# A change to a kernel

A Trainium2 kernel in Tile. Each change is traced through the code before it is run; then its result is given, and at the end why.

## The inputs

From the reference program:

~~~python
D_MODEL = 1024
BATCH = 1
SEQ = 1024
DEPTH = 1
DEC_BATCH = 1
DEC_SEQ = 64
PAST_LEN = 1024
CHUNK = 64
EPS = 1e-6
NEG_INF = -1e30
RET_HEADS = 4
RET_DK = 256
RET_DV = D_MODEL // RET_HEADS
ROPE_BASE = 10000.0
SWA_HEADS = 16
SWA_KV_HEADS = 2
SWA_GROUP = SWA_HEADS // SWA_KV_HEADS
SWA_HD = 64
WINDOW = 128
WIN_CHUNKS = WINDOW // CHUNK
REL_BUCKETS = 32
REL_MAX_DIST = 128
N_MEM = 256
MEM_HEADS = 4
MEM_HD = D_MODEL // MEM_HEADS
D_FF = -(-(8 * D_MODEL) // (3 * 256)) * 256
SPLIT_SIZES = (RET_HEADS * RET_DK, RET_HEADS * RET_DK, RET_HEADS * RET_DV, RET_HEADS * RET_DV,
               SWA_HEADS * SWA_HD, SWA_KV_HEADS * SWA_HD, SWA_KV_HEADS * SWA_HD, D_MODEL, D_MODEL)
SPLIT_OFFS = tuple(int(o) for o in np.cumsum(SPLIT_SIZES)[:-1])
D_IN = sum(SPLIT_SIZES)
kernel_name = 'hybrid_retention_swa_stream_step'
~~~

The reference program's inputs, by name, type and shape:

~~~text
x_prompt: float32 [1, 1024, 1024]
x_sample: float32 [1, 64, 1024]
cache_ret_state: float32 [1, 1, 4, 256, 256]
cache_swa_k: float32 [1, 1, 128, 2, 64]
cache_swa_v: float32 [1, 1, 128, 2, 64]
cache_mem_k: float32 [1, 1, 256, 4, 256]
cache_mem_v: float32 [1, 1, 256, 4, 256]
mem_prompt: float32 [1, 256, 1024]
rel_bias: float32 [32, 16]
g_attn: float32 [1, 1024]
w_in: float32 [1, 1024, 7424]
w_ret_out: float32 [1, 1024, 1024]
w_swa_out: float32 [1, 1024, 1024]
w_mix_out: float32 [1, 1024, 1024]
swa_sinks: float32 [1, 16]
g_cross: float32 [1, 1024]
g_mem: float32 [1, 1024]
w_cq: float32 [1, 1024, 1024]
w_mk: float32 [1, 1024, 1024]
w_mv: float32 [1, 1024, 1024]
w_co: float32 [1, 1024, 1024]
g_ffn: float32 [1, 1024]
w_gate: float32 [1, 1024, 2816]
w_up: float32 [1, 1024, 2816]
w_down: float32 [1, 2816, 1024]
g_final: float32 [1024]
~~~

## The kernel

This version passes the check below. Parts that the changes do not touch are left out, as marked.

~~~python
import math
from contextlib import ExitStack, contextmanager
import numpy as np
import concourse.bacc as bacc
import concourse.bass as bass
import concourse.tile as tile
from concourse import mybir
from concourse.bass_utils import run_bass_kernel_spmd
F32 = mybir.dt.float32
F32R = mybir.dt.float32r
AF = mybir.ActivationFunctionType
ALU = mybir.AluOpType
# ... lines 13 to 15 left out
P = 128
D = 1024
KT = D // P
SEQ = 1024
SMP = 64
T = SEQ + SMP
CH = ((0, 384), (384, 384), (768, 320))
CQ = ((0, 256), (256, 256), (512, 256), (768, 320))
BLK = 256
# ... lines 25 to 34 left out
HALF = T // 2
HC = HALF // 2
OPS = ("B11", "T1", "T2", "B21", "T3", "B22", "T4", "B12")
def shape_constants():
    f32 = np.float32
    half = 128
# ... lines 41 to 90 left out
class Kernel:
    def __init__(self, nc, tc, io, decay):
        self.nc, self.tc, self.io, self.decay = nc, tc, io, decay
        self.later = []
        self.refill = None
    def load(self, out, in_):
        return self.nc.sync.dma_start(out, in_).ins
    def store(self, out, in_):
        self.nc.sync.dma_start(out, in_)
    def split(self, src, hi, lo):
        self.last_cast = self.nc.scalar.copy(hi, src).ins
        return self.nc.vector.tensor_tensor(out=lo, in0=src, in1=hi.bitcast(F32), op=ALU.subtract).ins
    def unit(self, src, blocks, width=P, room=None):
        return self.unit_parts(self.unit_raw(src, blocks, width, room), blocks, width)
    def unit_raw(self, src, blocks, width=P, room=None):
        raw = room() if room else self.wp.tile([P, 1024], F32, tag="raw", bufs=2, name="raw")
        self.loaded = self.load(raw[:, :blocks * width].rearrange("p (a b) -> p a b", b=width), src)
        return raw
    def unit_parts(self, raw, blocks, width=P):
        parts, per = [], 512 // width
        for a in range(0, blocks, per):
            w = min(per, blocks - a) * width
            q = self.new_op()
            self.split(raw[:, a * width:a * width + w], q[:, 0, :w], q[:, 1, :w])
            parts += [(q[:, 0, i:i + width], q[:, 1, i:i + width]) for i in range(0, w, width)]
        return parts
    def new_op(self):
        return self.wp.tile([P, 2, 512], F32R, tag="wq", bufs=self.wbufs, name="wq")
    def mm3(self, ps, wh, wl, xh, xl, start, stop):
        mm = self.nc.tensor.matmul
        mm(ps, wh, xh, start=start, stop=False)
        mm(ps, wh, xl, start=False, stop=False)
        self.last_mm = mm(ps, wl, xh, start=False, stop=stop).ins
    def dense(self, unit, xs, c0, n):
        ps = self.dense_psum()
        nk = len(xs)
        for k in range(nk):
            self.mm3(ps[:, :n], *unit[k], xs[k][:, 0, c0:c0 + n], xs[k][:, 1, c0:c0 + n], k == 0, k == nk - 1)
# ... lines 129 to 134 left out
    def weight_ops(self, raws, n=512, skip=()):
        nc = self.nc
        half = [[raws[i][:, j * n:(j + 1) * n] for j in range(2)] for i in range(2)]
        (a11, a12), (a21, a22) = half
        add, sub = ALU.add, ALU.subtract
        w = {}
        def put(name, src):
            if name in skip:
                return
            q = w[name] = self.new_op()
            self.split(src, q[:, 0, :n], q[:, 1, :n])
# ... lines 146 to 159 left out
        return self.ps.tile([P, 2, 512], F32, tag="q", name="pq")
    def multiply(self, ps, w, xs, first=True, last=True):
        mm = self.nc.tensor.matmul
        for k, x in enumerate(xs):
            ks = slice(k * P, (k + 1) * P)
            start, stop = first and k == 0, last and k == len(xs) - 1
            for c in range(2):
                cs = slice(c * HC, (c + 1) * HC)
                mm(ps[:, c, :HC], w[:, 0, ks], x[:, 0, cs], start=start, stop=False)
                mm(ps[:, c, :HC], w[:, 0, ks], x[:, 1, cs], start=False, stop=False)
            for c in range(2):
                self.last_mm = mm(ps[:, c, :HC], w[:, 1, ks], x[:, 0, c * HC:(c + 1) * HC], start=False, stop=stop).ins
        return ps[:, :, :HC]
    def product(self, w, x, name, operand):
        ps = self.multiply(self.bank_pair(), w[name], x[operand])
        if self.refill is not None:
            self.refill(operand)
        return ps
    def plain_weights(self, raws, n=512):
        w = {}
        for j in range(2):
            for i in range(2):
                q = w[i, j] = self.new_op()
                self.split(raws[i][:, j * n:(j + 1) * n], q[:, 0, :n], q[:, 1, :n])
        return w
    def plain(self, w, x, emit, early=None):
        ps = {}
# ... lines 187 to 192 left out
        if early is not None:
            with self.tc.issue_after(self.last_mm):
                early()
        out = [part(i, 0, 1) for i in range(2)]
        out.append(part(0, 1, 1))
        with self.tc.issue_after(self.last_mm):
# ... lines 199 to 203 left out
    def strassen(self, w, x, emit, part=False):
# ... lines 205 to 207 left out
        ps = self.product(w, x, "P1", "B11")
        self.run_later()
        nc.scalar.copy(u1, ps)
# ... lines 211 to 213 left out
        ps = self.product(w, x, "P7", "T3")
# ... lines 215 to 218 left out
    def gained(self, dst, c0, n, src, g, k):
        nc = self.nc
        hi, lo = dst[:, 0, c0:c0 + n], dst[:, 1, c0:c0 + n]
        nc.scalar.mul(hi, src, g[:, k:k + 1])
        nc.vector.scalar_tensor_tensor(lo, src, g[:, k:k + 1], hi.bitcast(F32), ALU.mult, ALU.subtract)
    def add_square(self, acc, src, first, pool, n):
        nc = self.nc
        if first:
# ... lines 227 to 231 left out
    def rsqrt(self, out, ps, count, root=None, times=None):
        with self.tc.high_priority():
            self.rsqrt_steps(out, ps, count, root, times)
    def rsqrt_steps(self, out, ps, count, root, times):
# ... lines 236 to 245 left out
        if root is not None:
            nc.vector.tensor_tensor(out=root, in0=v, in1=out, op=ALU.mult)
        if times is not None:
            self.last_step = nc.vector.tensor_tensor(out=out, in0=out, in1=times, op=ALU.mult).ins
    def token_rstd(self, r, squares, spans, count, root=None, times=None):
        ps = self.norm_psum("pt")
        pv = ps[:, :2 * len(spans)].rearrange("p (t two) -> p t two", two=2)
        for i, (a, w) in enumerate(spans):
            for j, sq in enumerate(squares):
# ... lines 255 to 265 left out
    def spread(self, out, r):
# ... lines 267 to 270 left out
        for i, (a, w) in enumerate(spans):
            nc.tensor.matmul(pb[:, a:a + w], r[:, i:i + 1].broadcast_to([P, P]), self.ident, start=True, stop=True)
        nc.scalar.copy(out, pb[:, :n])
    def run(self):
        nc, tc, io = self.nc, self.tc, self.io
        with ExitStack() as ctx:
            cp = ctx.enter_context(tc.tile_pool(name="const", bufs=1, reuse_waits="tile"))
            self.np = ctx.enter_context(tc.tile_pool(name="norm", bufs=1, reuse_waits="tile"))
            dp = ctx.enter_context(tc.tile_pool(name="scratch", bufs=1, reuse_waits="tile", space=DRAM))
# ... lines 280 to 282 left out
            self.load(self.gains, io["g_all"])
# ... lines 284 to 286 left out
            self.root = cp.tile([P, len(CH), 3], F32, name="root")
# ... lines 288 to 296 left out
            self.d_swa = dp.tile([KT, P, T], F32, name="d_swa")
            self.d_gate = [dp.tile([KT, P, T], F32, name=f"d_gate{i}") for i in range(3)]
            self.d_mix = dp.tile([KT, P, T], F32, name="d_mix")
            self.d_h = [dp.tile([KT, P, T], F32, name=f"d_h{i}") for i in range(2)]
            self.d_op = dp.tile([len(OPS), FT // 2, P, HALF], F32, name="d_op")
            self.d_rb = dp.tile([16, 64 * 256], F32, name="d_rb")
            self.d_qkv = dp.tile([3, KT, P, T], F32, name="d_qkv")
            self.d_skv = dp.tile([2, P, T], F32, name="d_skv")
            self.d_sq = dp.tile([NPAIR // 2, P, 17, 2, 64], F32, name="d_sq")
            with ExitStack() as sctx:
                self.rings = [Ring(sctx.enter_context(tc.tile_pool(name=f"ring{i}", bufs=1, reuse_waits="tile", side="right")))
                              for i in range(2)]
                self.mem = sctx.enter_context(ExitStack())
# ... lines 310 to 316 stand in the diff
                rp = sctx.enter_context(tc.tile_pool(name="rf", bufs=1, reuse_waits="tile", side="right"))
                self.rstd_f = rp.tile([P, T], F32, name="rstd_f")
                self.temp = sctx.enter_context(ExitStack())
                self.new_b12(self.temp, side="right")
                self.cross_out_phase()
                self.ffn_phase()
    def weights(self, bufs):
        self.left.close()
        self.wbufs = bufs
        self.wp = self.left.enter_context(self.tc.tile_pool(name="weights", bufs=2, reuse_waits="tile"))
    def sums_pool(self, ctx):
        self.fp = ctx.enter_context(self.tc.tile_pool(name="fa", bufs=1, reuse_waits="tile"))
    @contextmanager
    def plain_psum(self, **where):
        with ExitStack() as ctx:
            pd = ctx.enter_context(self.tc.tile_pool(name="pd", bufs=3, reuse_waits="tile", space=PSUM, **where))
            self.dense_psum = lambda: pd.tile([P, 512], F32, tag="d", name="pd")
            yield
    def new_b12(self, ctx, **where):
        bp = ctx.enter_context(self.tc.tile_pool(name="b12", bufs=1, reuse_waits="tile", **where))
        self.b12 = bp.tile([P, 4, 2, HALF], F32R, name="b12")
    def busy(self, count):
        ps = self.bank_pair()[:, 0, :P]
        for i in range(count):
            self.last_mm = self.nc.tensor.matmul(ps, self.ones, self.ones, start=True, stop=True).ins
    def start_phase(self, ctx):
        nc, tc, io = self.nc, self.tc, self.io
# ... lines 344 to 351 left out
        raws = [self.wp.tile([P, 1024], F32, tag="raw", bufs=2, name="raw") for i in range(2)]
        def columns(j):
            for i in range(2):
                self.load(raws[i][:, j * 512:(j + 1) * 512].rearrange("p (k m) -> p k m", m=P), io["w_v"][i][:, 4 * j:4 * j + 4])
        def pieces(k0, t):
            hs = slice(t * HALF, (t + 1) * HALF)
            for k in range(k0, k0 + 4):
                x = xr()
                self.load(x, io["xT"][k, :, hs])
                nc.scalar.mul(self.xg[k][:, hs], x, g[:, k:k + 1])
        for n, (k0, t) in enumerate(((0, 0), (0, 1), (4, 0), (4, 1))):
            pieces(k0, t)
# ... lines 364 to 367 left out
        self.load(self.ident, io["c_ident"])
# ... lines 369 to 371 left out
    def token_squares(self):
        nc, tags = self.nc, ("kt", "vb", "ss", "st")
        for t in range(2):
            hs = slice(t * HALF, (t + 1) * HALF)
            for k in range(KT):
                x = self.ra.tile([P, HALF], F32, tag=tags[k % 4], bufs=1, name="xsq")
                self.load(x, self.io["xT"][k, :, hs])
# ... lines 379 to 384 left out
        ps = self.norm_psum("pt")
# ... lines 386 to 391 left out
    def spread_roots(self):
        for c0, n in ((0, 512), (512, 512), (1024, SMP)):
# ... lines 394 to 398 left out
            self.nc.scalar.copy(self.rstd[:, c0:c0 + n], pb[:, :n])
    def memory_phase(self, mp):
        nc, tc, io = self.nc, self.tc, self.io
        g_mem = self.gains[:, 4, :]
        mr = self.mem.enter_context(tc.tile_pool(name="mr", bufs=1, reuse_waits="tile", side="right"))
# ... lines 404 to 407 left out
        for k in range(KT):
            x = mp.tile([P, NMEM], F32, tag="mraw", bufs=2, name="mraw")
            self.load(x, io["memT"][:, k, :])
# ... lines 411 to 416 left out
            if k % 2:
                yield
        self.token_rstd(self.mtok, [macc], self.spans(NMEM), D)
        yield
        self.spread(macc, self.mtok)
        for m in range(KT):
            ps = self.dense(self.unit(io["w_mk"][m], KT, room=room), ms, 0, NMEM)
            o = out()
            nc.vector.tensor_tensor(out=o, in0=ps, in1=macc, op=ALU.mult)
            self.store(self.d_mk[m // 2, :, m % 2, :], o)
            self.store(io["o_mk"][m], o)
            yield
        for h in range(H):
            us = [self.unit(io["w_mv"][h, i], 4, 256, room) for i in range(2)]
            if h == H - 1:
                self.first_units = us
                yield
                return
            for t in range(2):
# ... lines 436 to 441 left out
                self.store(self.d_mv[h, :, t, :], o)
                self.store(io["o_mv"][t * P:(t + 1) * P, h * 256:(h + 1) * 256], o)
            yield
    def bias_table(self):
        nc, io = self.nc, self.io
# ... lines 447 to 449 left out
        self.load(table, io["rel_bias"])
        self.load(onehot, io["c_onehot"])
# ... lines 452 to 454 left out
        self.store(self.d_rb.rearrange("h (i c) -> h i c", c=256), rb.unsqueeze(1).broadcast_to([16, 64, 256]))
        row = self.np.tile([1, 16], F32, tag="row", bufs=1, name="row")
        self.load(row, io["sinks"])
        ps = self.norm_psum("ps")
# ... lines 459 to 462 left out
    def project_phase(self):
        nc, tc, io = self.nc, self.tc, self.io
        with ExitStack() as ctx:
# ... lines 466 to 472 left out
            first = self.start_phase(sctx)
            stage = self.early
            count = [0]
            half = lambda t: slice(t * HALF, (t + 1) * HALF)
# ... lines 477 to 480 left out
            def taken(ps, sb):
                o = staged()
                if sb is None:
                    nc.scalar.copy(o, ps)
# ... lines 485 to 487 left out
            def project(w, put, act=None, other=None):
                def emit(i, t, ps, sb):
                    o = taken(ps, sb)
                    (nc.vector if act is not None else nc.gpsimd).tensor_tensor(
                        out=o, in0=o, in1=self.rstd[:, half(t)], op=ALU.mult)
                    if act is not None:
                        nc.scalar.activation(o, o, act)
                    if other is not None:
                        r = op.tile([P, HALF], F32, tag="other", bufs=4, name="other")
                        self.load(r, other(i)[:, half(t)])
                        nc.gpsimd.tensor_tensor(out=o, in0=o, in1=r, op=ALU.mult)
                    put(i, t, o)
                cast = self.last_cast
                self.strassen(w, self.ops, emit)
                return cast
            def rotated(w, h, j):
                done = {}
                def emit(i, t, ps, sb):
# ... lines 506 to 509 left out
                    cos, sin = (rope[:, i, half(t)] for i in range(2))
# ... lines 511 to 516 left out
                    nc.gpsimd.tensor_tensor(out=a, in0=a, in1=sb, op=ALU.subtract)
                    nc.gpsimd.tensor_tensor(out=b, in0=b, in1=sa, op=ALU.add)
                    self.store(self.d_qkv[j, 2 * h, :, half(t)], a)
                    self.store(self.d_qkv[j, 2 * h + 1, :, half(t)], b)
                self.strassen(w, self.ops, emit)
            def values(w, h, by=self.strassen):
                def emit(i, t, ps, sb):
                    self.store(self.d_qkv[2, 2 * h + i, :, half(t)], taken(ps, sb))
                by(w, self.ops, emit)
            pair = lambda w, h: self.load_ops([io[w][2 * h + i] for i in range(2)])
            def queries(p):
                def put(i, t, o):
                    d = self.d_sq[p, :, :, i, :]
                    r = lambda x: x.rearrange("p (c q) -> p c q", q=64)
                    if t == 0:
                        self.store(d[:, 0:8, :], r(o[:, :512]))
                        self.store(d[:, 8, 0:32], o[:, 512:])
                    else:
                        self.store(d[:, 8, 32:64], o[:, :32])
                        self.store(d[:, 9:17, :], r(o[:, 32:]))
                return put
            values(first, 0, self.plain)
            first = pair("w_k", 0)
            sctx.close()
            stage, count = self.stage_tiles(), [0]
            with ExitStack() as rctx:
                self.ra = rctx.enter_context(tc.tile_pool(name="ra", bufs=1, reuse_waits="tile"))
                rope = self.ra.tile([P, 2, T], F32, name="rope")
                for t in range(2):
                    self.load(rope[:, :, half(t)], io["c_rope"][:, :, half(t)])
                for h in range(H):
                    rotated(pair("w_k", h) if h else first, h, 1)
                    if h == 0:
                        self.token_squares()
                    rotated(pair("w_q", h), h, 0)
                    if h == 0:
                        self.token_roots()
                        self.retention_setup()
                    else:
                        values(pair("w_v", h), h)
                    if h:
                        project(pair("w_sq", h - 1), queries(h - 1))
                    self.retention(h)
                    if h == 0:
# ... lines 561 to 566 stand in the diff
            op = ctx.enter_context(tc.tile_pool(name="op", bufs=1, reuse_waits="tile"))
# ... lines 568 to 575 stand in the diff
                    store = nc.gpsimd.dma_start if (idx, m) == (2, KT - 2) else nc.scalar.dma_start if idx else self.store
                    put = lambda i, t, o, idx=idx, m=m, store=store: store(self.d_gate[idx][m + i, :, half(t)], o)
                    other = None if idx else lambda i, m=m: self.d_ret[m + i]
                    with tc.issue_after(project(pair(w, m // 2), put, act, other)):
                        for i in range(steps.pop(0)):
                            if (idx, m, i) == (0, 6, 0):
                                with tc.issue_after(self.last_mm):
                                    next(memory)
                            else:
                                next(memory)
            next(memory)
            self.begin_swa()
    def retention_setup(self):
        nc, tab = self.nc, self.tab
        self.load(tab[:, 0], self.io["c_kdec"])
        self.load(tab[:, 1], self.io["c_gdec"])
# ... lines 592 to 608 left out
    def retention(self, h):
        nc, io = self.nc, self.io
# ... lines 611 to 613 left out
        self.load(dm, io["c_dmask"][h])
# ... lines 615 to 617 left out
        pair = lambda tag: ra.tile([P, 2, 2, BLK], F32R, tag=tag, bufs=1, name=tag)
# ... lines 619 to 622 left out
        for b in range(NBLK):
            c0 = b * BLK
            ks, qs, vf = pair("ks"), aside("qs"), new("vf")
            kraw, qraw = ks[:, 1].bitcast(F32), qs[:, 1].bitcast(F32)
            self.load(kraw, src(1, c0, BLK))
            self.load(vf, src(2, c0, BLK))
            self.load(qraw, src(0, c0, BLK))
            pk = self.turned(kraw, BLK)
            kt = pair("kt")
            for jt in range(2):
                kd = self.tok[:, 0, h, 2 * b + jt:2 * b + jt + 1]
                nc.scalar.mul(kt[:, 0, jt, :], pk[:, jt, :], kd)
                nc.vector.scalar_tensor_tensor(kt[:, 1, jt, :], pk[:, jt, :], kd, kt[:, 0, jt, :].bitcast(F32),
                                               ALU.mult, ALU.subtract)
            self.split(kraw, ks[:, 0], ks[:, 1])
            self.split(qraw, qs[:, 0], qs[:, 1])
            pv = self.turned(vf, BLK)
            vb = aside("vb")
            for jt in range(2):
                r = self.rtok[:, 2 * b + jt:2 * b + jt + 1]
                nc.scalar.mul(vb[:, 0, jt, :], pv[:, jt, :], r)
                nc.vector.scalar_tensor_tensor(vb[:, 1, jt, :], pv[:, jt, :], r, vb[:, 0, jt, :].bitcast(F32),
                                               ALU.mult, ALU.subtract)
            pss = self.bank("pss")
            for jt in range(2):
                js = slice(jt * P, (jt + 1) * P)
                for dt in range(2):
                    self.mm3(pss[:, jt, :], ks[:, 0, dt, js], ks[:, 1, dt, js], qs[:, 0, dt, :], qs[:, 1, dt, :],
# ... lines 651 to 653 left out
            for jt, first, a, n in ((0, 0, 0, BLK), (1, P, BLK, BLK - P)):
                nc.vector.scalar_tensor_tensor(sf[:, a:a + n], pss[:, jt, first:], self.rtok[:, 2 * b + jt:2 * b + jt + 1],
                                               dm[:, a:a + n], ALU.mult, ALU.mult)
            self.split(sf, ss[:, 0], ss[:, 1])
# ... lines 658 to 663 left out
            if b == 0:
                state = new("state")
                nc.scalar.copy(state, pkv)
# ... lines 667 to 669 left out
            for it in range(2):
# ... lines 671 to 674 left out
                if b > 0:
                    ts = slice(it * P, (it + 1) * P)
                    for dt in range(2):
                        self.mm3(po[:, it, :], qs[:, 0, dt, ts], qs[:, 1, dt, ts], st[:, 0, dt, :], st[:, 1, dt, :],
                                 False, dt == 1)
            if b < NBLK - 1:
                st = pair("st")
                self.split(state, st[:, 0], st[:, 1])
            self.ret_out(h, po, 2 * b, c0, BLK)
        self.store(io["o_rsp"][h].rearrange("(t p) e -> p t e", p=P), state)
# ... lines 685 to 687 left out
        self.load(s0, io["cstate"][h].rearrange("(t p) e -> p t e", p=P))
        vf = vf[:, :, :SMP]
        for j, x in ((1, kf), (2, vf), (0, qf)):
            self.load(x, src(j, SEQ, SMP))
# ... lines 692 to 709 left out
        self.store(io["o_rss"][h].rearrange("(t p) e -> p t e", p=P), s0)
        self.ret_out(h, po, 8, SEQ, SMP)
    def ret_out(self, h, po, t0, c0, n):
# ... lines 713 to 719 left out
        nc.scalar.copy(o[:w, :nt], po[:w, :nt])
# ... lines 721 to 731 left out
        self.store(self.d_ret[2 * h:2 * h + 2, :, c0:c0 + n].rearrange("t p c -> p t c"), turned[:, :, :n])
    def load_raws(self, srcs):
        raws = []
        for src in srcs:
            raw = self.wp.tile([P, 1024], F32, tag="raw", bufs=2, name="raw")
            self.load(raw.rearrange("p (k m) -> p k m", m=P), src)
            raws.append(raw)
        return raws
    def load_ops(self, srcs):
        return self.weight_ops(self.load_raws(srcs))
# ... lines 742 to 744 left out
    def mix_phase(self):
        with ExitStack() as ctx:
            filler = []
            def fill():
                pieces = self.filler()
                yield []
                yield [pieces] * 6
                count, steps, done = 48 - 10, 2 * 17, 0
                for i in range(steps):
                    goal = count * (i + 1) // steps
                    yield [pieces] * (goal - done)
                    done = goal
                yield [pieces] * 8
            self.swa(ctx, fill())
        self.merge_swa()
    def in_order(self, emit):
        with self.tc.issue_after(self.last_mm):
            return emit()
    def pieces(self, unit, xs, c0, n):
        ps = self.dense_psum()
        nk = len(xs)
        for k in range(nk):
            x = xs[k][:, :, c0:c0 + n]
            self.mm3(ps[:, :n], *unit[k], x[:, 0], x[:, 1], k == 0, k == nk - 1)
            if k == nk // 2 - 1:
                yield
        yield ps[:, :n]
    def swa(self, ctx, fill):
        nc, tc, io = self.nc, self.tc, self.io
        if True:
# ... lines 775 to 780 left out
            def keep():
                for src, o in ((kT, "o_sk"), (vT, "o_sv")):
                    self.store(io[o][0], src[:, SEQ - P:SEQ])
                    self.store(io[o][1], src[:, SEQ + SMP:KC])
            vtok = {}
            def values(lo):
                if lo not in vtok:
                    n = min(P, KC - lo)
                    pt = self.dense_psum()
                    self.last_mm = nc.tensor.transpose(pt[:n, :P], vT[:, lo:lo + n], self.ident).ins
                    vt = vtok[lo] = vts.pop(0)
                    nc.scalar.copy(vt[:n, :], pt[:n, :P])
                return vtok[lo]
            rows = [slice(v * 64, v * 64 + 64) for v in range(2)]
            units = [(v, i) for v in range(2) for i in range(2)]
            halves = [(c, hf) for c in range(17) for hf in range(2)]
# ... lines 797 to 801 left out
            def scores(c, hf):
                ks, j0, nk = keys(c)
# ... lines 804 to 807 left out
                for i in range(2):
                    for v in range(2):
                        self.last_mm = mm(pss[:, v, i * NKEY:i * NKEY + nk], qT[rows[v], 2 * hf + i, c % 4, :],
                                          kT[rows[v], ks:ks + nk], start=True, stop=True).ins
# ... lines 812 to 830 left out
                for v, i in units:
                    nc.scalar.activation(t[:, v, i, :nk], t[:, v, i, :nk], AF.Exp, bias=nm[:, v, i:i + 1],
                                         accum_out=den[:, v, i:i + 1])
                self.marks.append((ready, nc.scalar.activation(es, es, AF.Exp).ins))
# ... lines 835 to 840 left out
            def turn(c, hf):
                ks, j0, nk = keys(c)
                if hf == 0:
                    live[c] = [values(ks + k0) for k0 in range(0, nk, P)]
                t, vt = live.pop((c, hf)), live[c]
                parts = []
                for k0 in range(0, nk, P):
                    n = min(P, nk - k0)
                    pp = pw.tile([P, 512], F32, tag=f"pt{len(parts)}", name="pp")
                    for j, (v, i) in enumerate(units):
                        self.last_mm = nc.tensor.transpose(pp[:n, j * P:(j + 1) * P], t[:, v, i, k0:k0 + n], self.ident).ins
                    pT = sw.tile([P, 512], F32, tag=f"pT{len(parts)}", bufs=2, name="pT")
                    if len(parts) == 0:
                        nc.scalar.copy(pT[:n, :], pp[:n, :])
                    else:
                        nc.vector.tensor_copy(pT[:n, :], pp[:n, :])
                    parts.append((vt[k0 // P], pT, n))
                live[c, hf] = parts
            def weigh(c, hf):
                parts = live.pop((c, hf))
# ... lines 861 to 863 left out
                for j, (val, pT, n) in enumerate(parts):
# ... lines 865 to 873 left out
                if c % 2 == 1 or c == 16:
                    n = 128 if c % 2 == 1 else 64
                    c0 = (c // 2) * P
                    self.store(self.d_swa[:, :, c0:c0 + n].rearrange("m p c -> p m c"),
                               osb.rearrange("p m a q -> p m (a q)")[:, :, :n])
            n = len(halves)
            for i in range(-2, n):
                if i > 0:
                    self.in_order(lambda: weigh(*halves[i - 1]))
                if i + 2 < n:
                    self.in_order(lambda: scores(*halves[i + 2]))
                if i >= 0:
                    self.in_order(lambda: turn(*halves[i]))
                for pieces in next(fill):
                    self.in_order(lambda: next(pieces, None))
                if i == -2:
                    with tc.high_priority(), tc.issue_after(self.last_operand):
                        self.tokens(vT, 1, "cvT")
                if i == 2:
                    with tc.issue_after(self.last_operand):
                        self.load_queries(qTs, 4)
                if i == 8:
                    with tc.issue_after(self.last_operand):
                        keep()
            self.in_order(lambda: weigh(*halves[n - 1]))
            for pieces in next(fill):
                self.in_order(lambda: next(pieces, None))
    def begin_swa(self):
        tc, flat = self.tc, [t.rearrange("p a b -> p (a b)") for t in self.ring_tiles(0, KT, "swin", F32)]
        self.flat, self.kT = flat, flat[0][:, :KC]
        self.bias = flat[2][:, :NPAIR * NKEY].rearrange("p (a b) -> p a b", b=NKEY)
        self.qTs = [t[:, :16 * 2 * 64].rearrange("p (i c e) -> p i c e", i=4, c=4) for t in (flat[1], flat[7])]
        self.lds = [t[:, i * 384:(i + 1) * 384] for t in (flat[3], flat[6]) for i in range(5)]
        with tc.high_priority():
            self.tokens(self.kT, 0, "ckT")
            self.load_queries(self.qTs, 0)
            for e in range(2):
                src = self.d_rb.rearrange("(p e) c -> e c p", e=2)[e, 63:63 + 64 * 255, :]
                src = src.rearrange("(i c) p -> i p c", c=255)[:, :, :NKEY]
# ... lines 913 to 919 stand in the diff
        self.load(dst[:, SEQ + P:], self.d_skv[i, :, SEQ:])
# ... lines 921 to 940 stand in the diff
        self.load(qTs[c // 4 % 2][:, :, :nq, :].rearrange("p i c e -> p i (c e)"), src)
    def ring_tiles(self, i, n, what, dt=F32R):
        return [self.rings[i].tile(f"{what}{k}", dt) for k in range(n)]
    def m_major(self, units, chunks, tail=3, lead=0):
        n = len(units)
        groups = [range(lead)] if lead else []
        groups += [range(m, m + 1) for m in range(lead, n - tail)] + [range(n - tail, n)]
        for ms in groups:
            us = [units[m]() for m in ms]
            for c in chunks:
                for m, u in zip(ms, us):
                    yield m, u, c
    def filler(self):
# ... lines 954 to 959 stand in the diff
                for k in range(KT):
                    x = self.ms[k][:, :, t * P:(t + 1) * P]
                    self.mm3(ps[:, :256], x[:, 0], x[:, 1], *us[k // 4][k % 4], k == 0, k == KT - 1)
                    if k == 3:
                        yield
                o = ld()[:, :256]
                with tc.high_priority():
                    self.values_out = nc.scalar.mul(o, ps[:, :256], self.mtok[:, t:t + 1]).ins
# ... lines 968 to 987 stand in the diff
            bp = ctx.enter_context(tc.tile_pool(name="bq", bufs=2, reuse_waits="tile"))
            pn = ctx.enter_context(tc.tile_pool(name="pnb", bufs=1, reuse_waits="tile", space=PSUM))
            self.norm_psum = lambda name: pn.tile([P, 512], F32, tag="n", name=name)
            ld = lambda: bp.tile([P, 384], F32, tag="ld", bufs=8, name="ld")
            unit = lambda w: [lambda m=m: self.unit(io[w][m], KT) for m in range(KT)]
            swas = self.ring_tiles(0, KT, "swa")
            for c0, n in CH:
                for k in range(KT):
                    a = ld()
                    self.load(a[:, :n], self.d_swa[k, :, c0:c0 + n])
                    self.split(a[:, :n], swas[k][:, 0, c0:c0 + n], swas[k][:, 1, c0:c0 + n])
            mixs = self.ring_tiles(1, KT, "mix")
            for m, u, (c0, n) in self.m_major(unit("w_swa_out"), CH, lead=2):
                g, a = ld(), ld()
                self.load(g[:, :n], self.d_gate[2][m, :, c0:c0 + n])
                self.load(a[:, :n], self.d_mix[m, :, c0:c0 + n])
# ... lines 1004 to 1006 left out
                self.split(a[:, :n], mixs[m][:, 0, c0:c0 + n], mixs[m][:, 1, c0:c0 + n])
            self.xs = self.ring_tiles(0, KT, "xc")
            for m, u, (c0, n) in self.m_major(unit("w_mix_out"), CH):
                x = ld()
                self.load(x[:, :n], io["xT"][m, :, c0:c0 + n])
# ... lines 1012 to 1014 left out
                self.store(self.d_h[0][m, :, c0:c0 + n], x)
# ... lines 1016 to 1018 left out
                if m == KT - 1:
                    root = self.root[:, c0 // 384, :]
                    self.later.append(lambda acc=acc, root=root: self.to_rstd(acc, acc, root=root))
    def cross_phase(self):
        nc, tc, io = self.nc, self.tc, self.io
        mm = nc.tensor.matmul
        with ExitStack() as ctx:
            cp = ctx.enter_context(tc.tile_pool(name="cp", bufs=1, reuse_waits="tile"))
# ... lines 1027 to 1030 left out
            def small_softmax(ps, rows, units, p):
                nm = cp.tile([P, 2], F32, tag="nm", bufs=2, name="cnm")
                den = cp.tile([P, 2], F32, tag="den", bufs=2, name="cden")
                nc.vector.tensor_reduce(nm[:rows, :units], ps[:rows, :units, :], AX.X, ALU.max)
                nc.vector.tensor_scalar(nm[:rows, :units], nm[:rows, :units], -1.0 / 16, None, ALU.mult)
                for i in range(units):
                    nc.scalar.activation(p[:rows, i, :], ps[:rows, i, :], AF.Exp, bias=nm[:rows, i:i + 1], scale=1.0 / 16,
                                         accum_out=den[:rows, i:i + 1])
                nc.vector.reciprocal(den[:rows, :units], den[:rows, :units])
                for i in range(units):
                    nc.vector.tensor_scalar(p[:rows, i, :], p[:rows, i, :], den[:rows, i:i + 1], None, ALU.mult)
            def attend(h):
                us = [self.unit(io["w_cq"][2 * h + i], KT) for i in range(2)]
                hl = []
                for src in (self.d_mk, self.d_mv):
                    raw = t2("mraw")
                    self.load(raw, src[h])
                    s = cp.tile([P, 2, 2, 256], F32R, tag=f"m{len(hl)}", bufs=1, name="mkv")
                    self.split(raw, s[:, 0], s[:, 1])
                    hl.append(s)
                mk, mv = hl
                outs[h] = self.ring_tiles(1, 2, "co")
                for c0, n in CQ:
# ... lines 1054 to 1057 left out
                    qs = cp.tile([P, 2, 2, 256], F32R, tag="qs", bufs=2, name="cqs")
                    self.split(qf, qs[:, 0], qs[:, 1])
# ... lines 1060 to 1064 left out
                    for t in range(2):
                        for dt in range(2):
                            q = qs[:, :, dt, t * P:(t + 1) * P]
# ... lines 1068 to 1075 left out
                    self.split(pt, pT[:, 0], pT[:, 1])
# ... lines 1077 to 1082 left out
                    for dt in range(2):
                        o = outs[h][dt]
                        self.split(po[:, dt, :], o[:, 0, c0:c0 + 256], o[:, 1, c0:c0 + 256])
                ck, cv = t2("ck"), t2("cv")
                self.load(ck, io["cmkT"][h])
                self.load(cv, io["cmv"][h])
# ... lines 1089 to 1102 left out
                for dt in range(2):
                    o = outs[h][dt]
                    self.split(po[:, dt, :SMP], o[:, 0, SEQ:T], o[:, 1, SEQ:T])
# ... lines 1106 to 1108 left out
    def cross_out_phase(self):
        nc, tc, io = self.nc, self.tc, self.io
        with ExitStack() as ctx:
            cq = ctx.enter_context(tc.tile_pool(name="cq", bufs=1, reuse_waits="tile"))
            ctx.enter_context(self.plain_psum(side="right"))
            pn = ctx.enter_context(tc.tile_pool(name="pnc", bufs=1, reuse_waits="tile", space=PSUM, side="right"))
# ... lines 1115 to 1118 left out
            units = [lambda m=m: self.unit(io["w_co"][m], KT) for m in range(KT)]
            norms, rs = [], []
            for m, u, (c0, n) in self.m_major(units, CH, tail=2):
# ... lines 1122 to 1125 left out
                self.load(x, self.d_h[0][m, :, c0:c0 + n])
                ps = self.dense(u, self.couts, c0, n)
                nc.vector.tensor_tensor(out=x, in0=ps, in1=x, op=ALU.add)
                self.store(self.d_h[1][m, :, c0:c0 + n], x)
# ... lines 1130 to 1133 left out
                if m == KT - 1:
                    root = self.root[:, c0 // 384, :]
                    def first(acc=acc, root=root):
                        rs.append(self.some_rstd(acc, times=root))
                    norms.append((first, lambda acc=acc, i=len(norms): self.spread(acc, rs[i])))
# ... lines 1139 to 1153 left out
    def quarters(self, k):
        lo, hi = self.xg[k], self.xg[k + 4]
        return lo[:, :HALF], lo[:, HALF:], hi[:, :HALF], hi[:, HALF:]
    def put_op(self, name, k, src):
        o = self.ops[name][k]
        self.split(src, o[:, 0], o[:, 1])
    def put_sum(self, name, k, out, a, b):
        self.nc.vector.tensor_tensor(out=out, in0=a, in1=b, op=ALU.subtract)
        self.put_op(name, k, out)
    def operands_early(self):
        self.op_tiles(0, ("B11", "T1"))
        b12 = self.ops["B12"] = [self.b12[:, k] for k in range(4)]
        qs = [self.quarters(k) for k in range(4)]
        for k in range(4):
            self.put_op("B11", k, qs[k][0])
        for k in range(4):
            self.put_op("B12", k, qs[k][1])
# ... lines 1171 to 1174 left out
    def operands_late(self, sums=None):
        self.op_tiles(1, ("B21", "B22", "T2", "T3"))
        qs = [self.quarters(k) for k in range(4)]
        for k, (b11, b12, b21, b22) in enumerate(qs):
            self.put_op("B21", k, b21)
        for k, (b11, b12, b21, b22) in enumerate(qs):
            self.put_op("B22", k, b22)
        if sums is not None:
            sums()
            self.other_sums()
    def other_sums(self):
        qs = [self.quarters(k) for k in range(4)]
# ... lines 1187 to 1194 left out
        nc, tc, io = self.nc, self.tc, self.io
# ... lines 1196 to 1206 left out
    def gate_up(self, pairs):
        nc, io = self.nc, self.io
        pair = lambda w, fs: self.load_ops([io[w][f] for f in fs])
        first = self.plain_weights(self.load_raws([io["w_gate"][f] for f in pairs[0]]))
# ... lines 1211 to 1220 left out
        for n, fs in enumerate(pairs):
# ... lines 1222 to 1264 left out
            if n == 1:
                self.temp.close()
                more = self.temp.enter_context(self.tc.tile_pool(name="hl2", bufs=6, reuse_waits="tile", side="right"))
# ... lines 1268 to 1294 left out
    def down(self, starts):
        nc, io = self.nc, self.io
# ... lines 1297 to 1300 left out
        half = lambda m, t: y[m][:, t * HALF:(t + 1) * HALF]
# ... lines 1302 to 1327 left out
                raws = [self.wp.tile([P, 1024], F32, tag="raw", bufs=2, name="raw") for i in range(2)]
# ... lines 1329 to 1352 left out
        for m in range(0, KT, 2):
            raw = self.wp.tile([P, 1024], F32, tag="raw", bufs=2, name="raw")
# ... lines 1355 to 1364 left out
    def finish(self, y, rest):
# ... lines 1366 to 1370 left out
        def product(c, m, q, xs):
            ps = bank()[:, :HC]
            for k, x in enumerate(xs):
                ks = slice(k * P, (k + 1) * P)
# ... lines 1375 to 1460 left out
def halves(w):
    k, m = w.shape
    return np.ascontiguousarray(w.reshape(2, 4, P, m // 256, 256).transpose(3, 0, 2, 1, 4))
def kernel(**inputs):
# ... lines 1465 to 1479 left out
    arr["w_sq"] = tiles(part[4].reshape(D, 2, 8, 64).transpose(0, 2, 1, 3).reshape(D, D))
    arr["w_sk"] = tiles(part[5])[0]
    arr["w_sv"] = tiles(part[6])[0]
    arr["w_ga"] = tiles(part[7])
    arr["w_gb"] = tiles(part[8])
    arr["w_ret_out"] = tiles(a["w_ret_out"][0])
# ... lines 1486 to 1498 left out
    io = {k: nc.dram_tensor(k, v.shape, mybir.dt.from_np(v.dtype), kind="ExternalInput").ap() for k, v in arr.items()}
# ... lines 1500 to 1503 left out
    for k, s in outs.items():
        io[k] = nc.dram_tensor(k, s, F32, kind="ExternalOutput").ap()
# ... lines 1506 to 1519 left out
~~~

## The check

Each version is built for the chip and then run in the instruction-level simulator with its race detector on. The run must end, and the outputs must be finite and agree with the reference within bounds. A version can fail by a data race, a semaphore race, a deadlock, NaN or inf, wrong values, a read of memory that it has not written, or a refusal by the build. The simulator fills memory that was never written with NaN and refuses most reads of bytes that still belong to an earlier tile. Tile gives a tile its slot at its first write; tiles of one tag take their slots in the order in which the code first writes them, while other ready work may be reordered; a deadlock over slots is found when the kernel is built. The race detector takes semaphore waits and drains, with what follows from them, as order. Queue order serves between TensorE's matmuls and transposes, except in the row-tile case below; on another engine it does not order a compute instruction's write after an earlier compute instruction's read, whatever the distance. It also counts as data races, when nothing orders them, two engines on one PSUM bank and 32-partition quadrant, reads included; two matmuls from different row tiles of one tiling mode into one bank and quadrant; and two Pool instructions in which different Q7 cores both read or both write the same 16 partitions, the cores being counted from each operand's start partition. A wait on an engine's compute instruction covers its earlier compute instructions. Most reads of SBUF or PSUM bytes last written under another tensor's name are refused, padding included.

## Change 1, to the kernel above

~~~diff
--- before.py
+++ after.py
@@ -310,7 +310,7 @@
                 self.left = sctx.enter_context(ExitStack())
                 self.weights(5)
                 self.project_phase()
-                with self.plain_psum():
+                with self.plain_psum(side="right"):
                     self.mix_phase()
                     self.mem.close()
                     self.cross_phase()
@@ -561,6 +561,8 @@
                         self.spread_roots()
                     if h == 1:
                         self.bias_table()
+            project(self.load_ops((io["w_sk"], io["w_sv"])), lambda i, t, o: self.store(self.d_skv[i, :, half(t)], o))
+            project(pair("w_sq", 3), queries(3))
             fctx.close()
             self.weights(6)
             self.sums_pool(ctx)
@@ -568,8 +570,6 @@
             mp = ctx.enter_context(tc.tile_pool(name="mp", bufs=1, reuse_waits="tile"))
             self.dense_psum = lambda: self.norm_psum("pd")
             memory = self.memory_phase(mp)
-            project(self.load_ops((io["w_sk"], io["w_sv"])), lambda i, t, o: self.store(self.d_skv[i, :, half(t)], o))
-            project(pair("w_sq", 3), queries(3))
             steps = [0, 0, 0, 0, 1, 2, 2, 3, 3, 3, 2, 0]
             for idx, w, act in ((1, "w_ga", AF.Sigmoid), (0, "w_rg", AF.Silu), (2, "w_gb", AF.Sigmoid)):
                 for m in range(0, KT, 2):
@@ -913,7 +913,7 @@
                 self.loaded = self.load(self.bias[e * 64:(e + 1) * 64], src)
         self.rets = [self.rings[1].tile(f"ret{k}", slot=i) for k, i in enumerate((0, 1, 4, 5, 6, 7, 2, 3))]
         self.marks = []
-        self.first_out = self.unit_parts(self.ret_operands(*CH[0]), KT)
+        self.first_loads()
     def tokens(self, dst, i, cache):
         self.load(dst[:, :SEQ], self.d_skv[i, :, :SEQ])
         self.load(dst[:, SEQ:SEQ + P], self.io[cache])
@@ -921,20 +921,35 @@
     def ld(self):
         self.lds.append(self.lds.pop(0))
         return self.lds[-1]
-    def later_operands(self, c0, n):
+    def first_loads(self):
+        nc, (c0, n) = self.nc, CH[0]
+        after, self.first = self.loaded, []
+        raw = self.unit_raw(self.io["w_ret_out"][0], KT)
+        for k in range(KT):
+            a = self.ld()[:, :n]
+            with self.tc.issue_after(after):
+                self.last_operand = self.load(a, self.d_gate[0][k, :, c0:c0 + n])
+            r = self.rets[k][:, :, c0:c0 + n]
+            self.first.append((a, r[:, 0], r[:, 1]))
+            nc.scalar.copy(r[:, 0], a)
+        qs = [self.new_op() for i in range(2)]
+        for i, q in enumerate(qs):
+            a = raw[:, i * 512:(i + 1) * 512]
+            nc.scalar.copy(q[:, 0], a)
+            self.first.insert(i * 5, (a, q[:, 0], q[:, 1]))
+        self.first_out = [(q[:, 0, i:i + P], q[:, 1, i:i + P]) for q in qs for i in range(0, 512, P)]
+    def first_low(self):
+        with self.tc.issue_after(self.marks[-1][0]):
+            for a, hi, lo in self.first:
+                self.nc.vector.tensor_tensor(out=lo, in0=a, in1=hi.bitcast(F32), op=ALU.subtract)
+    def later_operands(self, c0, n, ks):
         a, b = self.marks[-1]
-        with self.tc.issue_after(a), self.tc.issue_after(b), self.tc.issue_after(self.values_out):
-            self.ret_operands(c0, n)
-    def ret_operands(self, c0, n):
-        after, raw = self.loaded, None
-        for k in range(KT):
-            if k == 5 and c0 == 0:
-                raw = self.unit_raw(self.io["w_ret_out"][0], KT)
-            a = self.ld()
-            with self.tc.issue_after(after):
-                self.last_operand = self.load(a[:, :n], self.d_gate[0][k, :, c0:c0 + n])
-            self.split(a[:, :n], self.rets[k][:, 0, c0:c0 + n], self.rets[k][:, 1, c0:c0 + n])
-        return raw
+        with self.tc.issue_after(a), self.tc.issue_after(b):
+            for k in ks:
+                x = self.ld()[:, :n]
+                with self.tc.issue_after(self.last_operand):
+                    self.last_operand = self.load(x, self.d_gate[0][k, :, c0:c0 + n])
+                self.split(x, self.rets[k][:, 0, c0:c0 + n], self.rets[k][:, 1, c0:c0 + n])
     def load_queries(self, qTs, c):
         nq = min(4, 17 - c)
         src = self.d_sq[:, :, c:c + nq].rearrange("i p c a q -> p i (c a q)")
@@ -954,6 +969,7 @@
         nc, tc, io = self.nc, self.tc, self.io
         if True:
             ld, rets = self.ld, self.rets
+            self.first_low()
             us, h = self.first_units, H - 1
             for t in range(2):
                 ps = self.dense_psum()
@@ -968,20 +984,28 @@
                 nc.gpsimd.dma_start(self.d_mv[h, :, t, :], o)
                 nc.gpsimd.dma_start(io["o_mv"][t * P:(t + 1) * P, h * 256:(h + 1) * 256], o)
                 yield
-            for m in range(KT):
-                with tc.issue_after(self.last_operand):
-                    u = self.unit(io["w_ret_out"][m], KT) if m else self.first_out
-                for i, (c0, n) in enumerate(CH):
-                    if m == 0 and i < 2:
-                        self.later_operands(*CH[i + 1])
-                    g = ld()
-                    self.load(g[:, :n], self.d_gate[1][m, :, c0:c0 + n])
-                    for ps in self.pieces(u, rets, c0, n):
-                        if ps is None:
-                            yield
-                    nc.vector.tensor_tensor(out=g[:, :n], in0=ps, in1=g[:, :n], op=ALU.mult)
-                    self.store(self.d_mix[m, :, c0:c0 + n], g[:, :n])
-                    yield
+            with tc.issue_after(self.values_out):
+                units = {0: self.first_out, 1: self.unit(io["w_ret_out"][1], KT)}
+            order = [(m, c) for c in range(3) for m in range(2)] + [(m, c) for m in range(2, KT) for c in range(3)]
+            halves = [range(4), range(4, KT)]
+            extra = {2: (1, 0), 3: (1, 1), 7: (2, 0), 9: (2, 1)}
+            step = 0
+            for m, c in order:
+                c0, n = CH[c]
+                if m not in units:
+                    units[m] = self.unit(io["w_ret_out"][m], KT)
+                u, g = units[m], ld()
+                self.load(g[:, :n], self.d_gate[1][m, :, c0:c0 + n])
+                for ps in self.pieces(u, rets, c0, n):
+                    if step in extra:
+                        i, j = extra.pop(step)
+                        self.later_operands(*CH[i], halves[j])
+                    step += 1
+                    if ps is None:
+                        yield
+                nc.vector.tensor_tensor(out=g[:, :n], in0=ps, in1=g[:, :n], op=ALU.mult)
+                self.store(self.d_mix[m, :, c0:c0 + n], g[:, :n])
+                yield
     def merge_swa(self):
         nc, tc, io = self.nc, self.tc, self.io
         with ExitStack() as ctx:
~~~

### Trace

1. The diff, hunk by hunk.
 - `plain_psum(side="right")`: the three `pd` banks move to the right end of PSUM.
 - The two `project` calls (sk/sv, sq 3) move ahead of `fctx.close()` and `self.weights(6)`, so they use the earlier weight pool, tags `raw` and `wq`.
 - `begin_swa` calls `first_loads()` in place of `unit_parts(ret_operands(...))`.
 - `first_loads` touches one `raw`, eight `lds` slices, the high half of `rets[0..7]` columns 0:384, and two `wq`. `first_low` writes the low halves. `later_operands` takes a list `ks`.
 - `filler` runs `first_low`, then a new `order` of (m, c), with `extra` choosing when chunks 1 and 2 are split into `rets`.

2. PSUM side. Does the pool nest legally? `pd` opens after `project_phase` has ended and closes after `cross_phase`. The bank count stays three. `cross_out_phase` already calls `self.plain_psum(side="right")`, so the keyword reaches `tile_pool` legally. The pools on left-out lines 775 to 780 are unseen, but a moved side does not change their number.

3. Moved projections. Do they use a name defined too late? `project` touches `op` only in `if other is not None`, and both calls pass no `other`. They need `self.rstd`, written by `spread_roots` at h == 0, and `self.ops`, used by every earlier `project`. The loop already ran `project(pair("w_sq", h - 1), ...)` under that same weight pool. The stores into `d_skv` and `d_sq` still precede the loads in `begin_swa`. What `fctx` holds stands on left-out lines; it is still open here, just as it was for the loop's calls.

4. `first_loads` by hand. `after = self.loaded` is read before `unit_raw` overwrites it, so it is the last bias load. k = 0: `self.ld()` gives the first of ten 384-wide slices, `[:, :384]`. k = 7 gives the eighth. Ten slices exceed eight, so no slice repeats before `first_low`. The list has 8 entries; `insert(0, ...)` and then `insert(5, ...)` give q0, k0 to k3, q1, k4 to k7. Widths agree: `raw[:, i*512:(i+1)*512]` against `q[:, 0]` of 512. `first_out` has 2 × 4 = 8 pairs of 128 columns, one for each k.

5. Are there enough `wq` slots? `first_units` holds two units of 4 blocks at width 256, hence `per` = 2 and two tiles each: 4. `first_out` adds 2, in all 6, which is `weights(6)`. Unit 1 takes two slots freed when both value products have run, and unit 2 takes the other two freed. Unit 3 takes the two of `first_out`, whose last reader is (0, 2), earlier in the code. For `raw` (2 bufs), unit 1 takes the second slot and unit 2 waits for the reads of `first_low`. Each wait points back in program order, so no cycle over slots is visible.

6. Is `self.marks` empty when `first_low` reads `self.marks[-1][0]`? `fill()` yields `[]` at i = -2 and the first pieces at i = -1. By then `scores` has run for `halves[0]` and `halves[1]`, each appending. The list has two entries.

7. Does the count of pieces agree? `fill` asks 6 + 38 + 8 = 52. The values part yields 2 per t, hence 4; the products yield 2 × 24 = 48. The sum is 52, and `order` has 6 + 18 = 24 entries. It fits.

8. When are chunks 1 and 2 in `rets` written? `pieces` with nk = 8 issues `mm3` for k = 0..3, yields None, issues k = 4..7, then yields `ps[:, :n]`. The loop body runs after each yield, and `step` is tested before `step += 1`. Thus body 2s follows the first half of product s and body 2s+1 follows its second half.
 - Product 0 = (0, 0): bodies 0 and 1. It reads chunk 0, written in `first_loads` and `first_low`.
 - Product 1 = (1, 0): bodies 2 and 3. Body 2 writes chunk 1 for k 0..3, body 3 for k 4..7.
 - Product 2 = (0, 1): bodies 4 and 5. Its matmuls come after body 3, so chunk 1 is complete.
 - Product 3 = (1, 1): bodies 6 and 7. Body 7 writes chunk 2 for k 0..3, columns 768:1088.
 - Product 4 = (0, 2): its k = 0..3 matmuls precede body 8 and read what body 7 wrote. Its k = 4..7 matmuls run next, before the generator's final yield. Body 9 runs only after that yield, and `extra[9] = (2, 1)` then splits chunk 2 for k 4..7.

9. Is there another writer of `rets[4..7][:, :, 768:1088]` before product 4's second half? `first_loads` writes only `CH[0]`, columns 0:384. `first_low` writes the low halves of those same views. `later_operands` has written chunk 1 (384:768) for all k and chunk 2 for k 0..3 only. The `rets` tiles are new in `begin_swa` (`self.rings[1].tile(f"ret{k}", slot=i)`), and the removed code had split chunk 2 before its first product. No printed writer covers these bytes.

10. Could Tile put the late split first? Tile follows the dependencies of the traced order. The matmul is traced first, so the split becomes a write after that read and must wait for it. The `in_order` wrapper adds edges in the same direction. No schedule gives product 4 its values: `mm3` at k = 4 reads `x[:, 0]` and `x[:, 1]` with 320 unwritten columns on 128 partitions.

11. What is in those bytes? Ring 1's slots are reused storage under a new tile name. They hold either an earlier tile's data, whose read is refused, or unwritten NaN. Both are met at the matmul's read itself.

12. Remaining places. Body 9's `ld()` calls rotate slices whose earlier readers and writers are traced, so Tile orders them. Product 5 and all m ≥ 2 come after body 9 and read complete chunks. The final tail of 8 pieces only completes `order`.

13. Weighing: the one fault found is certain on every schedule. At (m, c) = (0, 2) the second half reads `rets[4..7]` columns 768:1088 one step before they are first written. No earlier fault showed in the moved projections, slots or PSUM pool. The forecast is that the run stops on a read of bytes this tile never wrote; NaN downstream is the less likely label.

Verdict before the run: it reads memory that it has not written, or goes out of bounds (chance of passing: 4 in 100).

### Result

The version read memory that it had not written, or went out of bounds.

~~~text
RuntimeError: Attempt to read data for sbuf tensor ret4_9728 (id: 828) accessed memory that's potentially conflicting with
  - T3_249 (line 90, 
~~~

## Trying a fix

Steps 8 and 9 found it: `extra` places `(2, 1)` at body 9, after product 4's second half. That half starts with k = 4, hence `ret4_9728` (id 828). `T3_249`, with its own cut "line 90", is the earlier tile whose bytes remain there.

~~~diff
--- before.py
+++ after.py
@@ -989,5 +989,5 @@
             order = [(m, c) for c in range(3) for m in range(2)] + [(m, c) for m in range(2, KT) for c in range(3)]
             halves = [range(4), range(4, KT)]
-            extra = {2: (1, 0), 3: (1, 1), 7: (2, 0), 9: (2, 1)}
+            extra = {2: (1, 0), 3: (1, 1), 7: (2, 0), 8: (2, 1)}
             step = 0
             for m, c in order:
~~~

Body 8 runs between the two halves of product 4, so chunk 2 for k 4..7 is written before its first matmul read; chunk 1 already meets that order. The four `ld()` calls now follow the gate load, but ten slices keep that gate intact until its product. Tile counts and the 52 pieces stay the same. The remaining risk is a fault elsewhere in the moved projections or on left-out lines that the early stop hid. Chance of passing: 87 in 100.

The patched version passed the check.

The patched version passed in the simulator and was not run on a chip. The patch cures the fault: chunk 2 for k = 4..7 is split before the matmuls that read it. It gives up no part of the change and moves one split a body earlier. The forecast's "now follow the gate load" marks nothing new: body 9's `ld()` calls followed that load too. No other printed place needs mending.

## Why change 1 failed

Tile orders a read after the writes traced before it; a read traced before the first write gets no data dependency on that write. The check refuses most reads of bytes last written under another tile's name, this matmul's among them. Before the change, `later_operands` ran ahead of `self.pieces` and split a whole chunk over all eight k, so each chunk was complete before its first product.

On a chip (not run) the matmuls would take leftover bytes for half the contraction, and `d_mix` for m = 0, columns 768:1088, would likely be wrong.

The trace in hindsight. The forecast was right, and by the real cause. Step 8 decided it by running the bodies by hand; step 9 excluded other printed writers.

Two side remarks are false. Step 10: "The `in_order` wrapper adds edges in the same direction". `issue_after(self.last_mm)` adds edges only to TensorE instructions, so the splits get none from it; the data dependency holds them back. Step 13: "one step before they are first written". `step` is already 9 when those matmuls are traced, and body 9 follows in the same trip.

Step 11 left stale data or NaN open; the message settles it as an earlier tile's data. Steps 2 and 3 rested partly on left-out lines; the patched version keeps both moves and passes the check.

To carry over. When operand preparation is interleaved with a generator that issues matmuls before it yields, list, per yield, which operand slices were written earlier, and check the first consumer of each slice. A body run after the second yield is too late for that same product.
